# A change to a kernel

A Trainium2 kernel in raw Bass. Each change is traced through the code before it is run; then its result is given, and at the end why.

## The inputs

From the reference program:

~~~python
D_MODEL = 1024
BATCH = 1
SEQ = 128
DEPTH = 1
DEC_BATCH = 1
DEC_SEQ = 256
PAST_LEN = 128
GRID_W = 64
D_CONV = 512
CONV_W = 3
N_GLA_HEADS = 4
HEAD_DK = 128
HEAD_DV = 128
D_GLA_K = N_GLA_HEADS * HEAD_DK
D_GLA_V = N_GLA_HEADS * HEAD_DV
GLA_RANK = 16
GLA_GATE_NORM = 16.0
GLA_CHUNK = 64
N_EXPERTS = 64
TOP_K = 8
D_EXPERT = 256
D_SHARED = 256
ROUTED_SCALE = 2.5
EPS = 1e-6
SPLIT_SIZES = (D_CONV, D_CONV, D_CONV, D_GLA_K, D_GLA_K, D_GLA_V, D_GLA_V, GLA_RANK, GLA_RANK, D_MODEL, D_MODEL)
D_IN_PROJ = sum(SPLIT_SIZES)
kernel_name = "hybrid_diffusion_conv_gla_moe_step"
_drawn_inputs = setup_inputs
def setup_inputs(seed: int = 0) -> dict:
    key = jax.random.key(seed)
    ks = jax.random.split(key, 32)
    nrm = lambda i, shape, s: jax.random.normal(ks[i], shape, jnp.float32) * s
    L = DEPTH
    return {
        "x_prompt": nrm(0, (BATCH, SEQ, D_MODEL), 1.0),
        "x_sample": nrm(1, (DEC_BATCH, DEC_SEQ, D_MODEL), 1.0),
        "state_gla": nrm(2, (DEC_BATCH, DEPTH, 2, N_GLA_HEADS, HEAD_DK, HEAD_DV), 0.5),
        "c": nrm(3, (DEC_BATCH, D_MODEL), 1.0),
        "c_ctx": nrm(4, (D_MODEL,), 1.0),
        "w_mod": nrm(5, (L, D_MODEL, 6 * D_MODEL), 0.5 * D_MODEL ** -0.5),
        "b_mod": nrm(6, (L, 6 * D_MODEL), 0.02),
        "norm1_w": 1.0 + nrm(7, (L, D_MODEL), 0.02),
        "w_in": nrm(8, (L, D_MODEL, D_IN_PROJ), D_MODEL ** -0.5),
        "conv_w": nrm(9, (L, CONV_W, D_CONV), CONV_W ** -0.5),
        "conv_b": nrm(10, (L, D_CONV), 0.02),
        "w_decay": nrm(11, (L, 2, GLA_RANK, D_GLA_K), GLA_RANK ** -0.5),
        "b_decay": nrm(12, (L, 2, D_GLA_K), 0.1),
        "gla_norm_w": 1.0 + nrm(13, (L, N_GLA_HEADS, HEAD_DV), 0.02),
        "w_br_conv": nrm(14, (L, D_CONV, D_MODEL), D_CONV ** -0.5),
        "w_br_gla": nrm(15, (L, D_GLA_V, D_MODEL), D_GLA_V ** -0.5),
        "w_out": nrm(16, (L, D_MODEL, D_MODEL), D_MODEL ** -0.5),
        "norm2_w": 1.0 + nrm(17, (L, D_MODEL), 0.02),
        "w_router": nrm(18, (L, D_MODEL, N_EXPERTS), D_MODEL ** -0.5),
        "b_router": nrm(19, (L, N_EXPERTS), 0.01),
        "w_gate_e": nrm(20, (L, N_EXPERTS, D_MODEL, D_EXPERT), D_MODEL ** -0.5),
        "w_up_e": nrm(21, (L, N_EXPERTS, D_MODEL, D_EXPERT), D_MODEL ** -0.5),
        "w_down_e": nrm(22, (L, N_EXPERTS, D_EXPERT, D_MODEL), D_EXPERT ** -0.5),
        "w_gate_s": nrm(23, (L, D_MODEL, D_SHARED), D_MODEL ** -0.5),
        "w_up_s": nrm(24, (L, D_MODEL, D_SHARED), D_MODEL ** -0.5),
        "w_down_s": nrm(25, (L, D_SHARED, D_MODEL), D_SHARED ** -0.5),
        "final_norm_w": 1.0 + nrm(26, (D_MODEL,), 0.02),
    }
def setup_inputs(seed=0):
    import zlib
    import numpy as np
    out = dict(_drawn_inputs(seed))
    spreads = {}
    factors = {'state_gla': 7.984,
     'conv_b': 21.588,
     'gla_norm_w': 17.115,
     'final_norm_w': 21.423,
     'norm2_w': 4.194}
    for name, (base, spread) in spreads.items():
        noise = np.random.default_rng([zlib.crc32(name.encode()), seed]).standard_normal(out[name].shape)
        drawn = base * np.exp(spread * noise) if base else spread * noise
        out[name] = __import__('jax').numpy.asarray(drawn.astype(out[name].dtype))
    for name, factor in factors.items():
        out[name] = (out[name] * factor).astype(out[name].dtype)
    return out
~~~

## The kernel

This version passes the check below. Parts that the changes do not touch are left out, as marked.

~~~python
from contextlib import ExitStack
import concourse.bass as bass
from concourse import mybir
F32 = mybir.dt.float32
BF16 = mybir.dt.bfloat16
I32 = mybir.dt.int32
U8 = mybir.dt.uint8
ALU = mybir.AluOpType
ACT = mybir.ActivationFunctionType
AX = mybir.AxisListType
P = 128
D = 1024
KT = D // P
CTX = 128
LAT = 256
TOK = CTX + LAT
NT = TOK // P
SEQ_OF = [0, 1, 1]
ROWS = 128
GRID = 64
DC = 512
CT = DC // P
NH = 4
CHUNK = 64
NCH = TOK // CHUNK
RANK = 16
GATE_NORM = 16.0
NE = 64
TOPK = 8
DE = 256
ROUTED_SCALE = 2.5
EPS = 1e-6
CLAMP = 80.0 * GATE_NORM
C_U, C_GB, C_GC, C_Q, C_K, C_V, C_GO, C_LR = (512 * i for i in range(8))
C_GBC = C_LR + 2 * RANK
C_GBG = C_GBC + D
UNITS = 5
UNIT = 2048
NXS = 6
FAR = 8192.0
FIXED = 2
PRIOR = 65536.0
BIG, MIDDLE = FIXED + 8, FIXED + 22
def plan_quads():
    def wide_and_narrow(i, r, q):
        return [(r, 32, 96), (q, 0, 32)] if i % 2 else [(r, 0, 96), (q, 96, 32)]
    fixed = [wide_and_narrow(i, i, NE - 1 - i) for i in range(FIXED)]
    big = [[(r, 0, 128)] for r in range(FIXED, BIG)]
    pairs = [wide_and_narrow(i, BIG + i, NE - 1 - FIXED - i) for i in range(MIDDLE - BIG)]
    narrow = NE - 1 - FIXED - len(pairs)
    for i in range((narrow + 1 - MIDDLE) // 2):
        r, q = MIDDLE + i, narrow - i
        pairs.append([(r, 64, 64), (q, 0, 64)] if i % 2 else [(r, 0, 64), (q, 64, 64)])
    first = fixed + [pairs.pop(0) for i in range(4)]
    n, m = len(big) + len(pairs), len(big)
    return first + [big.pop(0) if -(-i * m // n) < -(-(i + 1) * m // n) else pairs.pop(0) for i in range(n)]
QUADS = plan_quads()
# ... lines 58 to 65 stand in the diff
MID = {0: CHUNK // 2 - 1, 1: CHUNK // 2}
def mods_after(unit):
    places = [("k", 0), ("k", 1), ("q", 0), ("q", 1), ("v", 1), ("go", 0), ("go", 1), ("gbc", 0),
              ("gbc", 3), ("gbc", 3), ("gbg", 0), ("gbg", 0), ("gbg", 1), ("gbg", 1), ("gbg", 2), ("gbg", 2)]
    return [("mod", 1 + n // KT, n % KT) for n, place in enumerate(places) if place == unit]
def plan_units():
    units = [("mod", 0, k) for k in range(KT)]
    for name in ("u", "gc", "gb", "k", "q", "v", "go"):
        for i in range(2):
            units += [(name, i)]
            units += mods_after((name, i))
    for name in ("gbc", "gbg"):
        for i in range(4):
            units += [(name, i)]
            units += mods_after((name, i))
    units += [("wbc", 0), ("wbg", 0), ("wbc", 1), ("wbg", 1)]
    units += [("wo", i) for i in range(4)]
    return units
def plan_jobs():
    jobs = [("mod", 0), ("cols",)] + [("xT", k) for k in range(4)] + [("modT",)]
    jobs += [("xT", k) for k in range(6, KT)]
    jobs += [("lrp",), ("u", 0), ("lr",), ("u", 1)] + [("z", 0, h) for h in range(NH)]
    jobs += [("u", 2)] + [("z", 1, h) for h in range(NH)] + [("u", 3)]
    for name in ("gc", "gb", "k", "q"):
        jobs += [(name, c) for c in range(CT)]
    jobs += [("v", t) for t in range(NT)]
    jobs += [("go", c) for c in range(CT)]
    jobs += [("kt", d, h) for d in range(2) for h in range(NH)]
    jobs += [("mod", 1)]
    jobs += [("sc", d, 0) for d in range(2)]
    for h in range(NH):
        jobs += [("up", d, h, i) for d in range(2) for i in range(2)]
        jobs += [("gbc", h), ("o", h)]
        if h + 1 < NH:
            jobs += [("sc", d, h + 1) for d in range(2)]
        if h:
            jobs += [("ss", h - 1)]
    jobs += [("ss", NH - 1)]
    jobs += [("gbc", n) for n in range(NH, KT)]
    jobs += [("gbg", n) for n in range(6)] + [("mod", 2)] + [("gbg", n) for n in range(6, KT)]
    for n in range(KT):
        jobs += [("mc", n), ("mg", n)]
    for t in range(NT):
        jobs += [("out", i, t) for i in range(2)]
# ... lines 110 to 117 left out
def program(nc, x_prompt, x_sample, state_gla, c, c_ctx, w_mod, b_mod, norm1_w, w_in, conv_w, conv_b,
# ... lines 119 to 133 left out
    for j, after in zip(apart, (("kt", 1, 1), ("gbg", 1))):
# ... lines 135 to 138 left out
    h2_dram = nc.dram_tensor("h2_rows", [TOK, D], F32).ap()
    mods_dram = nc.dram_tensor("mod_rows_out", [4, 2, D], F32).ap()
    rows_dram = nc.dram_tensor("expert_rows", [TOK * TOPK, D], F32).ap()
    with ExitStack() as ctx:
# ... lines 143 to 147 left out
        top = [0]
        def take(n):
            a = top[0]
            top[0] += n
            assert top[0] <= SIZE, (top[0], SIZE)
            return a
        def at(a, *shape):
            n = 1
            for s in shape:
                n *= s
            v = arena[:, a:a + n]
            if len(shape) == 2:
                return v.rearrange("p (a b) -> p a b", b=shape[1])
            if len(shape) == 3:
                return v.rearrange("p (a b c) -> p a b c", b=shape[1], c=shape[2])
            if len(shape) == 4:
                return v.rearrange("p (a b c d) -> p a b c d", b=shape[1], c=shape[2], d=shape[3])
            return v
# ... lines 166 to 178 left out
        junk = at(a_conv, D)
# ... lines 180 to 184 left out
        x1n = at(a_rms, D)
        a_sq = take(768)
        squares = at(a_sq, 2, TOK)
        scale2_rows = at(a_sq, 2, D)
        shift2_rows = at(a_sq + 2 * D, 2, D)
# ... lines 190 to 195 left out
        take(4 * 3 * UNIT - top[0])
# ... lines 197 to 199 left out
        k_tail = at(a_decay, 2, NH, TOK)
        g1_rows = at(a_decay, 2, D)
        a_fac = take(6144)
        tail_f = at(a_fac, 2, NH, TOK)
        key_f = at(a_fac + 3072, 2, NH, TOK)
        g_conv = at(a_fac, KT, TOK)
        g_gla = at(a_fac + 3072, KT, TOK)
        shared_w = at(a_fac, 3, UNIT)
        wd = at(a_fac, 2, DC)
        lrT = at(a_fac + 1024, TOK)
        lrw = at(a_fac + 1024 + TOK, KT, 2 * RANK)
        lr_part = at(a_fac + 2048, TOK)
        a_hT = take(3072)
        hT = at(a_hT, KT, TOK)
        assert top[0] == NXS * 3 * UNIT
        a_cum = take(3072)
        cond_cols = at(a_cum, KT, 32)
        cum = at(a_cum, 2, NH, TOK)
        x1 = at(a_cum, NT, D)
        a_h2 = take(3072)
        qry_f = at(a_h2, 2, NH, TOK)
        norm2_rows = at(a_h2, 512)
        h2 = at(a_h2, NT, D)
        y_shared = h2
        a_x = take(4096)
        xn = at(a_x, NT, D)
        states = at(a_x, 2 * NH, 4, P)
        mod_acc = at(a_x, 2, 2 * D)
        g2_rows = at(take(2048), 2, D)
        gate_rows = at(a_x + 3 * D, D)
        folded = at(a_x + 3 * D + 512, 512)
        def score_tile(n):
            return at(a_x + 3 * NE * n, NT, NE)
        scores, biased, rest, chosen, rank = (score_tile(n) for n in range(5))
        top8 = at(a_x + 3 * NE * 5, NT, 8)
        weight_sum = at(a_x + 3 * NE * 5 + 24, NT)
        key_row = at(a_x + 3584, NE)
        key_col = at(a_x + 3648, 1)
        rank_col = at(a_x + 3649, 1)
        above = at(a_x + 3712, NE)
        below = at(a_x + 3776, NE)
        perm = at(a_x + 3840, NE)
        act_h = at(a_x + 2048, NT, DE)
# ... lines 243 to 256 stand in the diff
        mask = [arena[:, a:a + TOK // 4].bitcast(U8) for a in (take(TOK // 4), take(TOK // 4))]
        strips = at(take(P), P)
        take(P)
        rows_in = at(take(P), P)
        chosen_row = at(take(4), 2, 2)
        take(28)
        modT = at(take(96), 4, 4, 2)
        cols = at(take(44), 44)
        scale1 = at(take(16), KT, 2)
        scond = at(take(16), 2, KT)
        total = at(take(24), 24)
        a_last = at(take(48), 2, 24)
        router_b = at(take(NE), NE)
        x_T = at(a_z, KT, P)
        act_e = at(a_z + 1024, DE)
        actT_e = at(a_z + 1280, DE)
        qv = at(a_z + 1536, 2, 2, NT, 4)
        order_i = at(a_z + 1584, NE).bitcast(I32)
        wt = at(a_z + 1648, 4)
# ... lines 276 to 283 stand in the diff
        part_i = at(take(1), 1).bitcast(I32)
        part_f = at(take(1), 1)
        far = at(take(2), 2)
        most_f = at(take(1), 1)
        most_i = at(take(1), 1).bitcast(I32)
        tok_far = at(take(2 * NT), 2, NT)
        of_seq = at(take(8), 2, 4)
        a_before = take(64)
        before = arena[:, a_before:top[0]].bitcast(BF16)
        ones_b = arena[:, take(64):top[0]].bitcast(BF16)
        chosen_b = arena[:, take(96):top[0]].bitcast(BF16).rearrange("p (t e) -> p t e", t=NT)
        deal = {128: at(a_before, 128), 96: at(a_before + 128, 96), 64: at(a_iota, 64), 32: at(a_iota + 64, 32)}
        ident = at(take(P), P)
        ones = at(take(P), P)
        stat = at(take(16), 16)
        stat2 = at(take(16), 16)
        sem_names = ("mods_stored mods_spread sum_chain no_rows_ready rows_zeroed token_no_ready places_ready first_tile_summed spilled tile_folded cond_in cond_zeroed strips_ready shared_in chosen_ready perm_ready order_ready vals_ready tokens_ready moe_done norm_w_in rows_in routed_ready final_sq final_sqrt final_ready mean_ready low_summed ssil_ready state_done out_done zeroed scale_ready norm2_in small_in x_in state_in wd_in lr_in mod_b_in router_in x_again_in "
                     "act_chain dve_chain pool_chain mod_unit_used mod_unit_added mods_added "
                     "consts cond_ready sumsq xn_ready mod_ready rstd_ready "
                     "abs_ready log_ready cum_ready last_ready exp_ready fac_ready conv_done "
                     "sq_ready ro_ready sqrt_ready gla_ready merged_ready x1_ready "
                     "x1_sq x1_sqrt h2_ready h2_out").split()
        S = {n: sem(n) for n in sem_names}
        unit_in = [sem(f"unit_in{i}") for i in range(UNITS)]
        bank_full = [sem(f"bank_full{i}") for i in range(8)]
        bank_free = [sem(f"bank_free{i}") for i in range(8)]
        def bank(job):
            return banks[bank_of[job]]
        def full(eng, job):
            eng.wait_ge(bank_full[bank_of[job]], turn_of[job] + 1)
        def last_in(b):
            return [j for j in jobs if bank_of[j] == b][-1]
        def drained(eng, job):
            eng.wait_ge(bank_free[bank_of[job]], turn_of[job] + 1)
        def free(ins, job):
            ins.then_inc(bank_free[bank_of[job]], 1)
        w_in0, w_mod0 = w_in[0], w_mod[0]
        w_in_col = {"u": C_U, "gb": C_GB, "gc": C_GC, "q": C_Q, "k": C_K, "v": C_V, "go": C_GO,
                    "gbc": C_GBC, "gbg": C_GBG}
        def last_job(u):
            if u[0] == "mod":
                return ("mod", u[1])
            if u[0] in ("wbc", "wbg"):
                return ("m" + u[0][2], 4 * u[1] + 3)
# ... lines 328 to 372 left out
        ex_names = ("picked onehot_done tab_done rows_ready rows_seen xtr_done xT_a xT_b gu_done sil_done act_done "
# ... lines 374 to 379 left out
            X.append(d)
        spill_ready = sem("spill_ready")
        experts = [(i, rank) for i, quad in enumerate(QUADS) for rank, off, width in quad]
        load_order = list(range(FIXED)) + [r for i, r in experts if r >= FIXED]
        slot_of, turn_at = {}, {}
        for j, r in enumerate(load_order):
            freed = experts[j - NXS][1] if j >= NXS else None
            slot_of[r] = j if freed is None else slot_of[freed]
            turn_at[r] = 1 if freed is None else turn_at[freed] + 1
        tail_slots = [slot_of[r] for quad in QUADS[NQ - 3:NQ - 1] for r, off, width in quad]
        a_end = 3 * UNIT * slot_of[QUADS[NQ - 1][0][0]]
        last_w = at(a_end, D)
        x_g.append(at(a_end + 2 * D, D))
        y_e.append(at(a_end + 3 * D, D))
        onehot.append(at(a_end + 4 * D, NT, ROWS))
        pieces = [at(3 * UNIT * tail_slots[n // 3] + 2 * D * (n % 3), 2, D) for n in range(4 * NT)]
        def tiles(quad):
            if len(quad) == 1:
                return [(0, 128, quad[0][0])]
            step = 64 if quad[0][2] == 64 else 32
            return [(off + d, step, rank) for rank, off, width in quad for d in range(0, width, step)]
        def load_gate_up(eng, x, e, u, slot=None):
            v = u if slot is None else slot
            for n, w in enumerate((w_gate_e, w_up_e)):
                eng.dma_start(expert_w[:, v, UNIT * n:UNIT * n + UNIT],
                              w[0, bass.ds(e, 1)].rearrange("a (p k) f -> p (a k f)", p=P)).then_inc(x["w_gu"][u], 16)
        def load_down(eng, x, e, u, slot=None):
            v = u if slot is None else slot
            eng.dma_start(expert_w[:, v, 2 * UNIT:3 * UNIT],
                          w_down_e[0, bass.ds(e, 1)].rearrange("a (p k) n -> p (a k n)", p=P)).then_inc(x["w_dn"][u], 16)
        def most_left(eng):
            eng.wait_ge(S["tokens_ready"], 1)
            return eng.value_load(most_i[0:1, 0:1], min_val=0, max_val=TOK)
        def spill(eng, body, most=None):
            if most is None:
                most = most_left(eng)
            for c in range(TOK // ROWS):
                with eng.If(most > ROWS * c):
                    body(eng, X[1], c)
        def sum_bank(t, i):
            return banks[[0, 1, 2, 3, 4, 7][2 * t + i]]
        def add_kept(pe, g, t, halves=(0, 1)):
            pe.wait_ge(S["places_ready"], g + 1)
            pe.wait_ge(X[0]["y_a"], ADDED + g + 1)
# ... lines 424 to 430 stand in the diff
            piece_arrived(pe, n)
            for i in range(2):
                for k in range(2):
                    ins = pe.matmul(sum_bank(t, i)[:, :], ident, pieces[n][:, k, 512 * i:512 * i + 512],
                                    start=False, stop=(last and k == 1), skip_group_check=True)
            return ins
        def pick(pool, b, s, e):
            return pool.tensor_copy(qv[:, b % 2, s], vals[:, :, bass.ds(e, 1), :].rearrange("p t e v -> p t (e v)"))
        def mark(dve, b, s, off, width):
            return dve.tensor_tensor(onehot[b][:, :, off:off + width],
                                     deal[width].unsqueeze(1).to_broadcast([P, NT, width]),
                                     qv[:, b % 2, s, :, 0:1].to_broadcast([P, NT, width]), ALU.is_equal)
        def table(pe, b, s, off, width):
            for o, w in [(32, 32), (64, 64)] if (off, width) == (32, 96) else [(off, width)]:
                for t in range(NT):
                    ins = pe.matmul(banks[7][o:o + w, 0:4], onehot[b][:, t, o:o + w], qv[:, b % 2, s, t, :],
                                    start=(t == 0), stop=(t == NT - 1))
            return ins
        def row_numbers(dve, b):
            dve.tensor_tensor(rows_i[:, b, :], banks[7][:, 1:3], far, ALU.add)
            dve.tensor_scalar(of_seq[:, 0, b:b + 1], banks[7][:, 1:2], CTX - FAR, None, ALU.is_lt)
            dve.tensor_scalar(of_seq[:, 1, b:b + 1], banks[7][:, 1:2], CTX - FAR, None, ALU.is_ge)
            return dve.tensor_copy(wt[:, b:b + 1], banks[7][:, 3:4])
        bound = {}
        def gather_rows(pool, x, g, b):
            pool.sem_inc(x["rows_seen"], 1)
            pool.indirect_dma_start(out=x_g[b], out_offset=None, in_=h2_dram,
                                    in_offset=bass.IndirectOffsetOnAxis(ap=rows_i[:, g, 0:1], axis=0),
                                    bounds_check=bound["gather"], oob_is_err=False).then_inc(x["gathered"][b % 2], 16)
        def scatter_rows(pool, x, g, b):
            pool.sem_inc(x["rows_seen"], 1)
            pool.indirect_dma_start(out=rows_dram,
                                    out_offset=bass.IndirectOffsetOnAxis(ap=rows_i[:, g, 1:2], axis=0),
                                    in_=y_e[b], in_offset=None,
                                    bounds_check=bound["scatter"], oob_is_err=False).then_inc(x["scattered"][b % 2], 16)
        def rows_to_features(pe, b, part=range(KT)):
            for k in part:
                ins = pe.transpose(banks[k // 4][:, P * (k % 4):P * (k % 4) + P], x_g[b][:, P * k:P * k + P], ident)
            return ins
        def rows_from_tokens(pe, b, part):
            for k in part:
                for t in range(NT):
                    ins = pe.matmul(banks[k // 4][:, P * (k % 4):P * (k % 4) + P], h2[:, t, P * k:P * k + P],
                                    onehot[b][:, t, :], start=(t == 0), stop=(t == NT - 1))
# ... lines 475 to 555 left out
                j += len(quad)
        def pool_experts(pool, link):
            x = X[0]
            bound["gather"] = pool.to_reg(TOK - 1)
            bound["scatter"] = pool.to_reg(TOK * TOPK - 1)
            pool.wait_ge(S["gla_ready"], 1)
            full(pool, ("mod", 2))
            link(pool.memset(no_rows, 0.0))
            pool.sem_inc(S["no_rows_ready"], 1)
            full(pool, ("pos",))
            pool.wait_ge(S["perm_ready"], 2)
            for width, numbers in deal.items():
                blocks = width // 32
                link(pool.iota(numbers.bitcast(I32), pattern=[[8, blocks], [1, 8], [8 * blocks, 4]], base=1,
                               channel_multiplier=0))
                link(pool.tensor_copy(numbers, numbers.bitcast(I32)))
            pool.wait_ge(S["order_ready"], 1)
            pool.wait_ge(S["vals_ready"], 1)
            def prepare(i):
                if i >= 2:
                    pool.wait_ge(x["tab_done"], i - 1)
                for s, (rank, off, width) in enumerate(QUADS[i]):
                    e = pool.value_load(order_i[0:1, rank:rank + 1], min_val=0, max_val=NE - 1)
                    ins = pick(pool, i % 2, s, e)
                    if rank // 2 % 2:
                        link(ins)
                        place = qv[:, i % 2, s, :, 0:1]
                        ins = pool.tensor_scalar(place, place, -1.0, float(width + 1), ALU.mult, ALU.add)
                ins.then_inc(x["picked"], 1)
            def gather(i):
                if i in ON_CHIP:
                    return
                if i >= 2:
                    pool.wait_ge(x["xtr_done"], i - 1)
                pool.wait_ge(x["rows_ready"], i + 1)
                gather_rows(pool, x, i % 4, i % 2)
            def scatter(i):
                pool.wait_ge(x["y_a"], i + 1)
                pool.wait_ge(x["y_b"], i + 1)
                scatter_rows(pool, x, i % 4, i % 2)
            prepare(0)
            prepare(1)
            link(pool.memset(x_g[0], 0.0))
            pool.wait_ge(S["rows_zeroed"], 16 * 2 * NT)
            pool.wait_ge(S["h2_out"], 16 * NT)
            gather(0)
            gather(1)
            for i in range(ADDED):
                if i:
                    scatter(i - 1)
                if i + 2 < NQ:
# ... lines 607 to 613 stand in the diff
            for b in range(2):
                pool.wait_ge(x["scattered"][b], 16 * ((ADDED + 1 - b) // 2))
            pool.sem_inc(S["moe_done"], 1)
            spill(pool, pool_spill)
        def pe_experts(pe, x):
            def look_up(i):
                if i == 0:
                    drained(pe, last_in(7))
                pe.wait_ge(x["onehot_done"], i + 1)
                if i:
                    pe.wait_ge(x["rows_ready"], i)
                for s, (rank, off, width) in enumerate(QUADS[i]):
                    ins = table(pe, i % 2, s, off, width)
                ins.then_inc(x["tab_done"], 1)
            def transpose_x(i, part):
                if i == 0:
                    drained(pe, last_in(part))
                if part == 0 and i not in ON_CHIP:
                    among = [j for j in range(i % 2, i + 1, 2) if j not in ON_CHIP]
                    pe.wait_ge(x["gathered"][i % 2], 16 * len(among))
                if i:
                    pe.wait_ge(x[("xT_a", "xT_b")[part]], i)
                if i in ON_CHIP:
                    pe.wait_ge(x["onehot_done"], i + 1)
                    ins = rows_from_tokens(pe, i % 2, range(4 * part, 4 * part + 4))
                else:
                    ins = rows_to_features(pe, i % 2, range(4 * part, 4 * part + 4))
                if part:
                    ins.then_inc(x["xtr_done"], 1)
            return look_up, transpose_x
        def pe_loop(pe, x, look_up, transpose_x, shared_down):
            for i, quad in enumerate(QUADS):
                parts = [(off, width, slot_of[rank]) for off, width, rank in tiles(quad)]
                for rank, off, width in quad:
                    pe.wait_ge(x["w_gu"][slot_of[rank]], 32 * turn_at[rank])
                pe.wait_ge(x["xT_a"], i + 1)
                pe.wait_ge(x["xT_b"], i + 1)
                if i >= 2:
                    pe.wait_ge(x["act_done"], i - 1)
                if i == 1:
                    drained(pe, last_in(3))
                gate_up(pe, banks[2 + i % 2], parts).then_inc(x["gu_done"], 1)
                if i == 0:
                    shared_down()
                if i + 2 < NQ:
                    look_up(i + 2)
                if i + 1 < NQ:
                    transpose_x(i + 1, 0)
                if i == NQ - 1:
                    add_kept(pe, 0, 0)
# ... lines 664 to 669 left out
                if i + 1 < NQ:
                    transpose_x(i + 1, 1)
                if i == NQ - 1:
                    add_kept(pe, 0, 1, (0,))
# ... lines 674 to 683 left out
        def act_x_half(act, x, i):
            act.wait_ge(x["xtr_done"], i + 1)
# ... lines 686 to 688 left out
        def act_experts(act, x):
# ... lines 690 to 692 left out
            for i in range(NQ):
# ... lines 694 to 705 left out
                if i + 1 < NQ:
# ... lines 707 to 710 left out
        def dve_experts(dve, x):
            def one_hot(i):
# ... lines 713 to 715 left out
                if i - 2 in ON_CHIP:
                    dve.wait_ge(x["xtr_done"], i - 1)
# ... lines 718 to 720 left out
            def numbers(i):
# ... lines 722 to 724 left out
                if i >= ADDED:
                    n = i - ADDED
                    dve.tensor_scalar(token_of[:, n:n + 1], banks[7][:, 1:2], FAR, None, ALU.add)
                row_numbers(dve, i % 4).then_inc(x["rows_ready"], 1)
            def x_half(i):
                dve.wait_ge(x["xtr_done"], i + 1)
# ... lines 731 to 734 left out
        def dve_loop(dve, x, link, one_hot, numbers, x_half):
# ... lines 736 to 748 left out
            for i in range(NQ):
                if i + 2 < NQ:
# ... lines 751 to 753 left out
                if i == NQ - 1:
                    most = most_left(dve)
                    dve.wait_ge(S["token_no_ready"], 1)
                    for n in range(NQ - ADDED):
                        dve.tensor_scalar(places[n], token_no, token_of[:, n:n + 1], None, ALU.is_equal)\
# ... lines 759 to 763 left out
                if i == NQ - 1:
# ... lines 765 to 767 left out
                if i + 2 < NQ:
                    numbers(i + 2)
                if i + 1 < NQ:
# ... lines 771 to 775 left out
                if i and i <= ADDED:
                    dve.wait_ge(x["scattered"][(i - 1) % 2], 16 * ((i + 1) // 2))
                out = y_kept[i - ADDED] if i >= ADDED else y_e[i % 2]
# ... lines 779 to 801 left out
        def pool_spill(pool, x, c):
            if c == 0:
                pool.sem_inc(spill_ready, 1)
            with pool.Fori(0, NE) as e:
# ... lines 806 to 809 left out
                gather_rows(pool, x, NQ % 4, 2)
                pool.wait_ge(x["y_a"], n + 1)
                pool.wait_ge(x["y_b"], n + 1)
                scatter_rows(pool, x, NQ % 4, 2)
# ... lines 814 to 816 left out
        def pe_spill(pe, x, c):
# ... lines 818 to 820 left out
            whole = [(0, ROWS, tail_slots[0])]
            with pe.Fori(0, NE) as e:
                n = e + NE * c
                pe.wait_ge(x["onehot_done"], e + (2 + (NE + 1) * c))
                table(pe, 2, 0, 0, ROWS).then_inc(x["tab_done"], 1)
                pe.wait_ge(x["gathered"][0], 16 * n + 16)
                rows_to_features(pe, 2).then_inc(x["xtr_done"], 1)
# ... lines 828 to 838 left out
            add_kept(pe, 0, 0)
            pe.wait_ge(x["act_done"], NE * (c + 1))
            add_kept(pe, 0, 1, (0,))
            rows_are_in(pe, c + 2)
        def act_spill(act, x, c):
            act.wait_ge(X[0]["y_b"], NQ)
            with act.Fori(0, NE) as e:
                n = e + NE * c
                act.wait_ge(x["xtr_done"], n + 1)
# ... lines 848 to 853 left out
                gate_of_prompt(act, NQ % 4).then_inc(x["gate_begun"], 1)
        def dve_spill(dve, x, c):
# ... lines 856 to 859 left out
            else:
                dve.wait_ge(x["y_a"], NE * c)
                ins = dve.tensor_scalar(vals[:, :, :, 0], vals[:, :, :, 0], -float(ROWS), None, ALU.add)
            ins.then_inc(x["onehot_done"], 1)
            with dve.Fori(0, NE) as e:
                n = e + NE * c
                dve.wait_ge(x["picked"], n + 1)
                mark(dve, 2, 0, 0, ROWS).then_inc(x["onehot_done"], 1)
                dve.wait_ge(x["tab_done"], n + 1)
                row_numbers(dve, NQ % 4).then_inc(x["rows_ready"], 1)
                dve.wait_ge(x["xtr_done"], n + 1)
# ... lines 871 to 874 left out
                gate_of_sample(dve, NQ % 4).then_inc(x["gate_done"], 1)
                dve.wait_ge(x["y_done"], n + 2)
                dve.wait_ge(x["gate_done"], n + 1)
                weighted_a(dve, y_e[2], NQ % 4).then_inc(x["y_a"], 1)
                weighted_b(dve, y_e[2], NQ % 4).then_inc(x["y_b"], 1)
# ... lines 880 to 883 left out
        def vector_part_a(dve, link):
# ... lines 885 to 893 left out
            link(dve.tensor_scalar(stat[:, 3:6], stat[:, 0:3], 1.0 / D, EPS, ALU.mult, ALU.add))
# ... lines 895 to 1105 left out
            def second_norm(t):
                dve.wait_ge(S["x1_sq"], 3 * t + 1)
                link(dve.tensor_scalar(stat[:, 3 + t:4 + t], stat[:, t:t + 1], 1.0 / D, EPS, ALU.mult, ALU.add))
# ... lines 1109 to 1114 left out
                link(dve.tensor_scalar(stat[:, 11 + t:12 + t], stat[:, 8 + t:9 + t], 1.0 / D, stat[:, 3 + t:4 + t],
# ... lines 1116 to 1156 left out
        def vector_part_b(dve, link):
# ... lines 1158 to 1221 left out
                if edge == FIXED:
                    free(ins, job)
                    drained(dve, job)
                else:
                    link(ins)
                link(dve.tensor_tensor(room, room, above, ALU.add))
                link(dve.tensor_tensor(count_row, count_row, above, ALU.subtract))
            link(dve.tensor_scalar(room, room, 32.0, None, ALU.add))
            link(dve.tensor_reduce(most_f, count_row, AX.X, ALU.max))
            link(dve.tensor_scalar(most_f, most_f, -32.0, 0.0, ALU.add, ALU.max))
            link(dve.tensor_copy(most_i, most_f))
            dve.sem_inc(S["tokens_ready"], 1)
            most = dve_loop(dve, X[0], link, one_hot, numbers, x_half)
            spill(dve, dve_spill, most)
            def add_row(t, row):
                link(dve.tensor_tensor(x1[:, t, :], x1[:, t, :], row, ALU.add))
            def add_piece_rows(n):
                piece_arrived(dve, n)
                for k in range(2):
                    add_row(n // 4, pieces[n][:, k, :])
            def add_products(t):
                dve.wait_ge(S["low_summed"], t + 1)
                for i in range(2):
                    part = slice(512 * i, 512 * i + 512)
                    link(dve.tensor_tensor(x1[:, t, part], x1[:, t, part], sum_bank(t, i)[:, :], ALU.add))
                    dve.sem_inc(S["routed_ready"], 1)
            def mean(t):
                dve.wait_ge(S["final_sq"], 2 * t + 2)
                link(dve.tensor_tensor(stat2[:, t:t + 1], stat2[:, t:t + 1], stat2[:, t + 3:t + 4], ALU.add))
                link(dve.tensor_scalar(stat[:, t:t + 1], stat2[:, t:t + 1], 1.0 / D, EPS, ALU.mult, ALU.add))
                dve.sem_inc(S["mean_ready"], 1)
            def normed(t):
                dve.wait_ge(S["final_sqrt"], t + 1)
                link(dve.reciprocal(stat[:, t + 3:t + 4], stat[:, t + 6:t + 7]))
                dve.wait_ge(S["norm_w_in"], 16)
                for i in range(2):
                    part = slice(512 * i, 512 * i + 512)
                    dve.scalar_tensor_tensor(out=x1[:, t, part], in0=x1[:, t, part], scalar=stat[:, t + 3:t + 4],
                                             in1=last_w[:, part], op0=ALU.mult, op1=ALU.mult)\
                        .then_inc(S["final_ready"], 1)
            piece_arrived(dve, 2)
            link(dve.tensor_tensor(pieces[2], pieces[2], pieces[3], ALU.add))
            link(dve.tensor_tensor(pieces[0], pieces[0], pieces[2], ALU.add))
# ... lines 1265 to 1275 stand in the diff
            add_products(2)
            normed(1)
            mean(2)
            normed(2)
        block = ctx.enter_context(nc.Block())
        @block.sync
        def _(sp):
            sp.dma_start(scond[:, 0, :], c_ctx.rearrange("(p k) -> p k", k=KT)).then_inc(S["cond_in"], 16)
            sp.dma_start(scond[:, 1, :], c.rearrange("b (p k) -> (b p) k", k=KT)).then_inc(S["cond_in"], 16)
            for n, u in enumerate(units):
                if n >= UNITS:
                    old = units[n - UNITS]
                    if old[0] == "mod" and old[1]:
                        sp.wait_ge(S["mod_unit_added"], KT * (old[1] - 1) + old[2] + 1)
                    elif old[0] == "mod" and old[2] < KT - 1:
                        sp.wait_ge(S["mod_unit_used"], old[2] + 1)
                    else:
                        full(sp, last_job(old))
                sp.dma_start(unit_view(u), unit_source(u)).then_inc(unit_in[n % UNITS], 16)
            sp.wait_ge(S["merged_ready"], 1)
            for n, w in enumerate((w_gate_s, w_up_s)):
                sp.dma_start(shared_w[:, n, :], w[0].rearrange("(p k) f -> p (k f)", p=P)).then_inc(S["shared_in"], 16)
            sp.dma_start(shared_w[:, 2, :].rearrange("p (k n) -> p k n", k=2),
                         w_down_s[0].rearrange("(k p) n -> p k n", p=P)).then_inc(S["shared_in"], 16)
            sp.wait_ge(S["no_rows_ready"], 1)
            for t in range(NT):
                for i in range(2):
                    sp.dma_start(all_rows[t][:, 4 * i:4 * i + 4, :], no_rows.unsqueeze(1).to_broadcast([P, 4, D]))                        .then_inc(S["rows_zeroed"], 16)
            sp.wait_ge(S["out_done"], 16)
            def store_h2(t):
                sp.wait_ge(S["h2_ready"], 2 * t + 2)
                sp.dma_start(h2_dram[P * t:P * t + P, :], h2[:, t, :]).then_inc(S["h2_out"], 16)
            store_h2(0)
            store_h2(1)
            full(sp, ("out", 1, NT - 1))
            load_gate_up(sp, X[0], 0, 0)
            load_down(sp, X[0], 0, 0)
            store_h2(2)
            load_gate_up(sp, X[0], 1, 1)
            load_down(sp, X[0], 1, 1)
            sp_experts(sp, X[0])
            sp.wait_ge(S["moe_done"], 1)
            sp.wait_ge(X[0]["y_done"], NQ - 2)
            for n in range(4 * NT):
                if n == 6:
                    sp.wait_ge(X[0]["y_done"], NQ - 1)
# ... lines 1322 to 1372 left out
        def _(act):
# ... lines 1374 to 1397 left out
            for t in range(NT):
                link(act.activation(u_sb[:, 0:3, :].rearrange("p a b -> p (a b)")[:, 0:D], xn[:, t, :], ACT.Square,
# ... lines 1400 to 1482 left out
            def spread_mods():
                act.wait_ge(S["out_done"], 16)
                act.wait_ge(S["mods_stored"], 16 * 8)
                for kind, rows in enumerate((g1_rows, shift2_rows, scale2_rows, g2_rows)):
                    act.dma_start(rows.rearrange("p s d -> p (s d)"),
                                  mods_dram[kind:kind + 1].rearrange("a s d -> a (s d)").to_broadcast([P, 2 * D]))\
# ... lines 1489 to 1532 left out
            act.dma_start(last_w, final_norm_w.unsqueeze(0).to_broadcast([P, D])).then_inc(S["norm_w_in"], 16)
# ... lines 1534 to 1544 left out
        def _(pe):
# ... lines 1546 to 1554 left out
            def modulation(u):
# ... lines 1556 to 1558 left out
                for q in range(4):
                    ins = pe.matmul(ps[32 * q:32 * q + 32, :], cond_cols[:, k, :], unit_view(u)[:, 512 * q:512 * q + 512],
                                    start=(k == 0), stop=(k == KT - 1), skip_group_check=True)
# ... lines 1562 to 1565 left out
            def sum_modulation(g):
# ... lines 1567 to 1569 left out
                for s in range(2):
                    for q in range(4):
                        ins = pe.matmul(ps[32 * q:32 * q + 2, :], chosen_row[:, s, :], mod_acc[:, s, 512 * q:512 * q + 512],
                                        start=(s == 0), stop=(s == 1), skip_group_check=True)
# ... lines 1574 to 1621 left out
            for k in range(KT):
                drained(pe, ("xT", k))
                r = slice(32 * (k % 4), 32 * (k % 4) + 32)
                ins = pe.matmul(ps[r, 0:TOK], lrw[:, k, :], hT[:, k, :], start=(k < 4), stop=(k >= 4), skip_group_check=True)
# ... lines 1626 to 1683 left out
            for h in range(NH):
# ... lines 1685 to 1698 left out
                for d in range(2):
                    drained(pe, ("sc", d, h))
                    for t in range(NT):
                        pe.matmul(ps[:, P * t:P * t + P], v_sb[:, t, P * h:P * h + P],
                                  masked[:, h % 2, d, P * t:P * t + P],
                                  start=(d == 0 and t == 0), stop=False, skip_group_check=True)
                project_part("gbc", h, 4, KT)
                for d in range(2):
# ... lines 1707 to 1714 left out
                    for n, (ch, st) in enumerate(starts):
                        ins = pe.matmul(bank(("o", h))[:, CHUNK * ch:CHUNK * ch + CHUNK], st,
                                        cum[:, d, h, CHUNK * ch:CHUNK * ch + CHUNK],
                                        start=False, stop=(d == 1 and n == 4), skip_group_check=True)
# ... lines 1719 to 1793 left out
            job = ("pos",)
            ps = start(job)
            for t in range(NT):
                for u in range(t):
                    pe.matmul(ps[:, NE * t:NE * t + NE], ones_b, chosen_b[:, u, :], start=(u == 0), stop=False)
                ins = pe.matmul(ps[:, NE * t:NE * t + NE], before, chosen_b[:, t, :], start=(t == 0), stop=True)
            finish(ins, job)
            shared_gate_up(0, 5, 7)
            job = ("order",)
            ps = start(job)
            pe.wait_ge(S["perm_ready"], 1)
            finish(pe.matmul(ps[0:1, 0:NE], part_f[0:NE, :], perm[0:NE, :], start=True, stop=True), job)
            look_up, transpose_x = pe_experts(pe, X[0])
            shared_gate_up(0, 7, KT)
            shared_gate_up(1)
            look_up(0)
            look_up(1)
            shared_gate_up(2)
            job = ("ranks",)
            ps = start(job)
            pe.wait_ge(S["perm_ready"], 2)
            finish(pe.matmul(ps[:, 0:NE], ones[0:NE, :], below[0:NE, :], start=True, stop=True), job)
            for t in range(NT):
                job = ("shT", t)
                ps = start(job)
                pe.wait_ge(S["ssil_ready"], NT + t + 1)
                for k in range(2):
                    ins = pe.transpose(ps[:, P * k:P * k + P], act_h[:, t, P * k:P * k + P], ident)
                finish(ins, job)
            transpose_x(0, 0)
            transpose_x(0, 1)
            def shared_down():
                for t in range(NT):
                    drained(pe, ("shT", t))
                    for i in range(2):
                        job = ("sy", t, i)
                        ps = start(job)
                        for k in range(2):
                            ins = pe.matmul(ps[:, :], actT_h[:, t, P * k:P * k + P],
                                            shared_w[:, 2, D * k + 512 * i:D * k + 512 * i + 512], start=(k == 0), stop=(k == 1))
                        finish(ins, job)
            drained(pe, last_in(2))
            pe_loop(pe, X[0], look_up, transpose_x, shared_down)
            spill(pe, pe_spill)
# ... lines 1838 to 1844 stand in the diff
        @block.vector
        def _(dve):
            count = [0]
            def link(ins):
                count[0] += 1
                ins.then_inc(S["dve_chain"], 1)
                dve.wait_ge(S["dve_chain"], count[0])
            vector_part_a(dve, link)
            vector_part_b(dve, link)
_INS = ["x_prompt", "x_sample", "state_gla", "c", "c_ctx", "w_mod", "b_mod", "norm1_w", "w_in", "conv_w", "conv_b",
        "w_decay", "b_decay", "gla_norm_w", "w_br_conv", "w_br_gla", "w_out", "norm2_w", "w_router", "b_router",
        "w_gate_e", "w_up_e", "w_down_e", "w_gate_s", "w_up_s", "w_down_s", "final_norm_w"]
_OUTS = [((1, CTX, D), "float32"), ((1, LAT, D), "float32"), ((1, 1, 2, NH, P, P), "float32")]
def kernel(**inputs):
    import numpy as _np
    import concourse.bacc as _bacc
    from concourse import mybir as _mybir
    from concourse.bass_utils import run_bass_kernel_spmd as _run
    nc = _bacc.Bacc("TRN2", target_bir_lowering=False, num_devices=1)
    arrays, args = {}, []
    for name in _INS:
        a = _np.ascontiguousarray(inputs[name])
        arrays[f"in_{name}_dram"] = a
        args.append(nc.dram_tensor(f"in_{name}_dram", a.shape, _mybir.dt.from_np(a.dtype), kind="ExternalInput").ap())
    for i, (shape, dtype) in enumerate(_OUTS):
        dt = _mybir.dt.from_np(_np.dtype(dtype))
        args.append(nc.dram_tensor(f"out_{i}_dram", shape, dt, kind="ExternalOutput").ap())
    program(nc, *args)
    r = _run(nc, [arrays], core_ids=[0])
    return tuple(r.results[0][f"out_{i}_dram"] for i in range(len(_OUTS)))
~~~

## The check

Each version is built for the chip and then run in the instruction-level simulator with its race detector on. The run must end, and the outputs must be finite and agree with the reference within bounds. A version can fail by a data race, a semaphore race, a deadlock, NaN or inf, wrong values, a read of memory that it has not written, or a refusal by the build. The simulator fills memory that was never written with NaN and refuses most reads of bytes that still belong to an earlier tile.

## Change 1, to the kernel above

~~~diff
--- before.py
+++ after.py
@@ -58,8 +58,8 @@
 NQ = len(QUADS)
 ON_CHIP = [15, 19, 23, 27, 31, 34]
 NARROW = NE - FIXED - (MIDDLE - BIG)
-ADDED = NQ - 2
-ON_PE = [[], [4, 5], [8, 9]]
+ADDED = NQ - 3
+ON_PE = [[], [5], [9]]
 assert all(len(quad) == 2 for quad in QUADS[NQ - 3:])
 SCAN = {0: [0, 1, 2, 3, 4, 5], 1: [1, 0, 5, 4, 3, 2]}
 LAST = {0: CHUNK - 1, 1: 0}
@@ -243,14 +243,14 @@
         actT_h = at(a_x + 2048 + 768, NT, DE)
         x_g = [at(a, D) for a in (a_x, a_x + D)]
         y_e = [at(a_x + 2 * D, D)] * 2
-        y_kept = [y_e[0], x_g[0]]
+        y_kept = [y_e[0], x_g[0], x_g[1]]
         no_rows = x_g[1]
-        token_no = at(a_x, TOK)
+        token_no = at(a_h2 + 2 * D + TOK, TOK)
         a_rows = take(1536)
         mod_rows = at(a_rows, 3, 512)
         vals = at(a_rows, NT, NE, 4)
         onehot = [at(a, NT, ROWS) for a in (a_rows + 768, a_rows + 768 + NT * ROWS)]
-        places = [at(a, TOK) for a in (a_rows + 768, a_rows + 768 + NT * ROWS)]
+        places = [at(a, TOK) for a in (a_rows + 768, a_rows + 768 + NT * ROWS, a_h2 + 2 * D)]
         a_z = take(512)
         wr = at(a_z, KT, NE)
         restart = at(take(TOK), TOK)
@@ -276,8 +276,8 @@
         rows_i = at(a_z + 1652, 4, 2).bitcast(I32)
         count_row = at(a_z + 1664, NE)
         room = at(a_z + 1728, NE)
-        token_of = at(a_z + 1792, 2)
-        assert a_z + 1794 <= top[0]
+        token_of = at(a_z + 1792, NQ - ADDED)
+        assert a_z + 1792 + NQ - ADDED <= top[0]
         a_iota = take(P)
         iota_i = at(a_iota, P).bitcast(I32)
         iota1 = iota_i.bitcast(F32)
@@ -424,7 +424,7 @@
             pe.wait_ge(X[0]["y_b"], ADDED + g + 1)
             for i in halves:
                 ins = pe.matmul(sum_bank(t, i)[:, :], places[g][:, P * t:P * t + P], y_kept[g][:, 512 * i:512 * i + 512],
-                                start=(g == 0), stop=(g == 0 or not ON_PE[t]), skip_group_check=True)
+                                start=(g == 0), stop=(g == 0 or (g == 2 and not ON_PE[t])), skip_group_check=True)
             return ins
         def add_piece(pe, n, last=False):
             t = n // 4
@@ -607,7 +607,7 @@
                     prepare(i + 2)
                     gather(i + 2)
             scatter(ADDED - 1)
-            pool.wait_ge(x["xtr_done"], ADDED + 1)
+            pool.wait_ge(x["xtr_done"], NQ - 1)
             link(pool.iota(token_no.bitcast(I32), pattern=[[1, TOK]], base=0, channel_multiplier=0))
             link(pool.tensor_copy(token_no, token_no.bitcast(I32)))
             pool.sem_inc(S["token_no_ready"], 1)
@@ -1265,11 +1265,13 @@
             for k in range(2):
                 add_row(0, pieces[0][:, k, :])
             add_products(0)
+            add_piece_rows(4)
             add_piece_rows(6)
             add_piece_rows(7)
             mean(0)
             normed(0)
             add_products(1)
+            add_piece_rows(8)
             add_piece_rows(10)
             mean(1)
             add_piece_rows(11)
@@ -1838,7 +1840,8 @@
             add_kept(pe, 0, 1, (1,))
             add_kept(pe, 0, 2)
             for t in range(NT):
-                ins = add_kept(pe, 1, t)
+                add_kept(pe, 1, t)
+                ins = add_kept(pe, 2, t)
                 for n in ON_PE[t]:
                     ins = add_piece(pe, n, n == ON_PE[t][-1])
                 ins.then_inc(S["low_summed"], 1)
~~~

### Trace

1. The hunks, in the diff's order.
- Lines 58 to 65: `ADDED` goes from `NQ - 2` to `NQ - 3`, and `ON_PE` from `[[], [4, 5], [8, 9]]` to `[[], [5], [9]]`.
- Lines 243 to 256: `y_kept` gains `x_g[1]`. `token_no` moves from `a_x` to `a_h2 + 2 * D + TOK`. `places` gains a third tile at `a_h2 + 2 * D`.
- Line 279: `token_of` becomes `NQ - ADDED` columns wide, with its assertion.
- `add_kept`: the stop flag of the matmuls into the sum banks.
- `pool_experts`: the `xtr_done` wait goes from `ADDED + 1` to `NQ - 1`.
- Vector tail: `add_piece_rows(4)` and `add_piece_rows(8)` are added.
- Tensor tail: `add_kept(pe, 2, t)` is added after `add_kept(pe, 1, t)`.

2. The constants. `fixed` has 2 quads. `big` covers ranks 2 to 9, which is 8 quads. `pairs` first gets `MIDDLE - BIG` = 14 entries. Then `narrow` = 64 - 1 - 2 - 14 = 47, and (47 + 1 - 24) // 2 = 12 more follow, giving 26 pairs. `NQ` = 2 + 8 + 26 = 36. `ADDED` was 34 and is now 33. Quads 33, 34 and 35 are kept on chip, and quads 0 to 32 are scattered.

3. Space for `token_of`. From `a_z`, the takes up to the assertion are 512 + 384 + 96 + 96 + 128 + 128 + 128 + 4 + 28 + 96 + 44 + 16 + 16 + 24 + 48 + 64 = 1812 words. The assertion needs 1792 + 3 = 1795, so it holds. No new `take` appears, and the arena does not grow.

4. Do the three kept outputs overwrite something still in use? `out = y_kept[i - ADDED] if i >= ADDED else y_e[i % 2]` gives `y_e[0]` for quad 33, `x_g[0]` for 34 and `x_g[1]` for 35.
- Before quad 33 writes, `dve.wait_ge(x["scattered"][(i - 1) % 2], 16 * ((i + 1) // 2))` waits for `scattered[0]` >= 16 * 17 = 272. Even quads 0 to 32 make 17 scatters, so the wait can be met and covers the last reader of `y_e[0]`.
- `x_g[0]` was last gathered for quad 32, because 34 is in `ON_CHIP`. `x_half` waits `xtr_done` >= i + 1 before that write.
- `x_g[1]` serves quad 35 itself, whose transposition precedes its output through the same wait.
These placements close.

5. Does `token_no` in the third row of `h2` destroy data that an on-chip quad still needs? `rows_from_tokens` reads `h2[:, t, ...]` for every t, and quad 34 is the last in `ON_CHIP`. The new wait is for `xtr_done` >= 35, which is the transposition of quad 34 (number 34, counted from one as 35). Since `ADDED + 1` was also 35 before, the threshold keeps its value. The iota and copy follow that read. `places[2]` is written by the Vector engine after `token_no_ready`, hence later still. `store_h2(2)` is complete before the first gather through `pool.wait_ge(S["h2_out"], 16 * NT)`. This closes as far as printed; any use of `y_shared` at this time is in omitted lines.

6. The GpSimd loop is the other user of `ADDED`:
`for i in range(ADDED):` / `if i: scatter(i - 1)` / `if i + 2 < NQ: prepare(i + 2); gather(i + 2)`, and then `scatter(ADDED - 1)`.
- First trips: i = 0 does `prepare(2)`, `gather(2)`. i = 1 does `scatter(0)`, `prepare(3)`, `gather(3)`.
- Middle: i = 16 does `scatter(15)`, `prepare(18)`, `gather(18)`.
- Last trip now: i = 32 does `scatter(31)`, `prepare(34)`, and `gather(34)`, which returns at once because 34 is on chip. Then comes `scatter(32)`.
Before the change the last trip was i = 33, which did `prepare(35)` and `gather(35)`. Is quad 35 prepared anywhere else? `prepare(0)`, `prepare(1)`, `gather(0)` and `gather(1)` are the only other calls printed in this function, and the hunk adds none after the loop. So `picked` stops at 35 increments, and the rows of quad 35 are never requested.

7. Who waits for quad 35? `pe_loop` still runs over all of `QUADS`, and at i = 34 calls `transpose_x(35, 0)`. There `among` holds the odd j from 1 to 35 outside `ON_CHIP`: 18 odd numbers less 15, 19, 23, 27 and 31, which is 13. The wait is `gathered[1]` >= 16 * 13 = 208. The gathers issued on that semaphore are for odd quads 1 to 33 outside the set, 12 of them, and each adds 16, so it ends at 192. No later wait or loop raises it: `pool_spill` works with `X[1]`, and it comes after the experts in any case. The Tensor engine's wait cannot be met.

8. Is the stall reached even earlier? At i = 33 `look_up(35)` waits for `onehot_done` >= 36, which is posted by `one_hot(35)` on the Vector engine. The body of `one_hot` is left out, but the printed spill form does `dve.wait_ge(x["picked"], n + 1)` before `mark`. If `one_hot` waits likewise, it needs `picked` >= 36 against 35, and the Vector engine stops. The Tensor engine then stops at `look_up(35)`, before `transpose_x(34, 0)`. `xtr_done` would stay at 34, and GpSimd would wait for 35 after `scatter(32)`. Whichever form the omitted lines have, step 7 still blocks the program.

9. Remaining places. The closing loop waits 16 * ((33 + 1 - b) // 2): 17 scatters on b = 0 and 16 on b = 1, which agrees with even quads 0 to 32 and odd quads 1 to 31. In `add_kept`, g = 0 starts the banks, g = 1 no longer stops, and g = 2 stops only where `ON_PE[t]` is empty, that is t = 0. For t = 1 and 2 the single piece 5 or 9 has `last` true. Pieces 4 and 8 move to the Vector engine by `add_piece_rows`, so every piece is still added once. The waits on `y_a` become 34, 35 and 36, matching quads 33, 34 and 35. These close on arithmetic, but they come after the stall.

10. Could a race be reported first? Only an omitted `one_hot` without a `picked` wait would read `qv` for quad 35 unprepared; the printed lines give no support for that. The failure met on every schedule is the missing `prepare(35)` and `gather(35)`: the loop bound served both as the scatter count and, through i + 2, as the reach of the prefetch, and `ADDED + 2` is now 35 rather than 36. The forecast is a hang near the last quads.

Verdict before the run: it deadlocks (chance of passing: 3 in 100).

### Result

The version deadlocked.

~~~text
DeadlockException: Deadlock detected!
simulate(): machine quiescent with 7 timeline(s) still parked — deadlock:
  The program has branches, so an instruction said to be still to come may never run.
  Core 0: DVE is stuck at I-9570 (EventSemaphore, just before kernel.py:440): picked_0 (Sem199) is 35 and must be >= 36. Everything found on this core that adds to it has run; PL I-3044 (TensorCopy, kernel.py:438) is the last in program order.
  Core 0: SP is stuck at I-1318 (EventSemaphore, just before kernel.py:785): moe_done (Sem119) is 0 and must be >= 1. PL I-3065 (EventSemaphore, just before kernel.py:412) would add 1, but comes 3 instructions after I-3058, where PL is stuck.
  Core 0: ACT is stuck at I-3932 (EventSemaphore, just before kernel.py:499): actp_done_0 (Sem210) is 33 and must be >= 34. PE I-7576 (Matmult, kernel.py:496) would add 1, but comes 22 instructions after I-7552, where PE is stuck; 2 more instructions would add to it.
  Core 0: PE is stuck at I-7552 (EventSemaphore, just before kernel.py:446): onehot_done_0 (Sem200) is 35 and must be >= 36. DVE I-9572 (TensorTensor, kernel.py:440) would add 1, but comes 2 instructions after I-9570, where DVE is stuck.
  Core 0: PL is stuck at I-3058 (Iota, kernel.py:611): xtr_done_0 (Sem204) is 34 and must be >= 35. PE I-7590 (Matmult, kernel.py:473) would add 1, but comes 35 instructions after I-7552, where PE is stuck; 1 more instruction would add to it.
~~~

## Trying a fix

Steps 6 to 8 found it. DVE waits for picked_0 >= 36 at 35 because prepare(35) is gone; PE, at onehot_done_0 35 of 36, and PL, at xtr_done_0 34 of 35, follow. The repair must restore both prepare(35) and gather(35) after scatter(32).

~~~diff
--- before.py
+++ after.py
@@ -608,4 +608,7 @@
                     gather(i + 2)
             scatter(ADDED - 1)
+            for i in range(ADDED + 2, NQ):
+                prepare(i)
+                gather(i)
             pool.wait_ge(x["xtr_done"], NQ - 1)
             link(pool.iota(token_no.bitcast(I32), pattern=[[1, TOK]], base=0, channel_multiplier=0))
~~~

The added loop runs once, for quad 35. It brings `picked` to 36 and `gathered[1]` to 208, and restores the old order: scatter 32, then the preparation and gather of quad 35. Its waits, `tab_done` 34, `rows_ready` 36 and `xtr_done` 34, need nothing that Pool posts later. The remaining risk is what the stall hid: `token_no` and `places[2]` in the third row of `h2`, the new piece order, and omitted users of either. The printed waits cover these uses. Chance of passing: 85 in 100.

The patched version passed the check.

The run confirms that quad 35 is prepared and gathered and that the values agree; the patched version was not run on a chip. This cures the fault in the order used before the change and gives up nothing of it. Widening the main loop to `NQ - 2` trips would also prepare and gather quad 35, but its last trip would already call `scatter(32)`, so the `scatter(ADDED - 1)` after the loop would have to go. The forecast's "The printed waits cover these uses" goes too far: they cannot cover users in left-out lines. No run tested the hunks for `token_no`, `places` or the pieces alone.

## Why change 1 failed

The rule is that a wait for a count needs increments that add up to it, from instructions that have run or can still run; it follows from the code. Before the change, `ADDED` was `NQ - 2`, so one bound fitted both the scatters and a prefetch two quads ahead. The Trainium skill's page on debugging hangs lists unsatisfiable semaphore waits as a cause of kernel hangs, so a chip would hang too (not run).

The trace in hindsight. The forecast was right, and step 6 decided it. Step 8 rested on the left-out body of `one_hot`, and the message settles that doubt: the Vector engine does wait for `picked`, so the stall comes at the earlier place that step 8 described. The shortfall of step 7, 192 against 208, is correct arithmetic but was not reached in this run.

The claim in step 9 that every piece is added once rests partly on left-out lines, since piece 1 is not printed as added. The patched version bears it out only within the simulator's check.

To carry over. When a constant that bounds a loop is lowered, check every loop bounded by it for work issued ahead by an offset, and recount the last index prepared against the loops that still run over the full range.
